# Two-layer trunk: convolution mixer, cross-attention, dense feed-forward, then expert feed-forward

A Trainium2 kernel in raw Bass, and a series of changes to it. Each change is traced through the code, then its result is given.

The kernel runs two layers over 256 tokens of width 1024: a mixer with pool, short-convolution and long-convolution groups, attention to a memory, then a dense feed-forward in layer 0 and a routed expert loop in layer 1. The sync engine streams weight pieces into seven `raw` buffers. ScalarE rounds each piece into one of three `w_hi` slots, VectorE writes the remainder to `w_lo`, and the tensor engine sums three products per piece in PSUM. The counts `raw_in`, `hi_done`, `lo_done` and `used` order that pipeline. Inside the mixer, ScalarE, VectorE and the tensor engine count their steps on `mix_act`, `mix_dve` and `mix_pe`, and a waiter finds its number from the position of a name in `MIX_ACT`, `MIX_DVE` or `MIX_PE`.

## The inputs

The reference program's inputs, by name, type and shape:

~~~text
x: float32 [1, 256, 1024]
mem: float32 [1, 256, 1024]
mix_norm_g: float32 [2, 1024]
w_in: float32 [2, 1024, 2176]
pool_w: float32 [2, 4, 64, 64]
pool_scale: float32 [2, 256]
sconv_w: float32 [2, 3, 384]
conf_w: float32 [2, 31, 384]
conf_b: float32 [2, 384]
conf_ln_g: float32 [2, 384]
conf_ln_b: float32 [2, 384]
group_norm_g: float32 [2, 1024]
w_out: float32 [2, 1024, 1024]
mem_norm_g: float32 [1024]
w_mem_kv: float32 [1024, 2048]
xattn_norm_g: float32 [2, 1024]
w_q: float32 [2, 1024, 1024]
w_o: float32 [2, 1024, 1024]
ffn_norm_g: float32 [2, 1024]
w_gu_dense: float32 [1, 1024, 5632]
w_down_dense: float32 [1, 2816, 1024]
w_router: float32 [1, 1024, 8]
w_gu_moe: float32 [1, 8, 1024, 7168]
w_down_moe: float32 [1, 8, 3584, 1024]
final_norm_g: float32 [1024]
~~~

## The kernel

This version passes the check below. Parts that the changes do not touch are left out, as marked.

~~~python
from contextlib import ExitStack
import concourse.bass as bass
from concourse import mybir
ALU = mybir.AluOpType
ACT = mybir.ActivationFunctionType
AX = mybir.AxisListType
F32 = mybir.dt.float32
F32R = mybir.dt.float32r
I32 = mybir.dt.int32
U32 = mybir.dt.uint32
P = 128
D = 1024
S = 256
NT = S // P
KD = D // P
EPS = 1e-6
NPOOL, NSC, NCONF = 2, 3, 3
NZ = NPOOL + 3 * NSC + 2 * NCONF
TAPS, SCTAPS = 31, 3
WINDOWS = (2, 4, 8, 16)
HEADS = 4
FF = 2816
NF = FF // 256
E = 8
FE = 3584
CE = FE // 512
SLOTS = 128
PIECE = 2048
RAW = 7
SPLIT = 3
AHEAD = SPLIT - 1
C_ID, C_ONE, C_TRI, C_IOTA, C_INV = 0, 128, 256, 384, 512
C_IOTA8 = C_INV + 2 * S
C_MEAN = C_IOTA8 + 8
C_ALL = C_MEAN + 128
ROWS = {}
# ... lines 37 to 41 left out
NROW = _at
NCW = TAPS * NCONF
WIN_CHUNKS = ((13, 4), (9, 4), (5, 4), (1, 4), (0, 1))
N_WIN, N_KV, N_SQ, N_FFN = 9, 8, 4, 3 * NF
# ... lines 46 to 58 left out
BASE = (layer_base(0), layer_base(1))
MOE0 = BASE[1]["end"][0]
NE_PIECE = 6 * CE
MIX_DVE = ("prod", "sconv_y", "pool_y", "y_sconv", "y_pool", "lo_pool", "lo_sconv", "conv", "centred",
           "scaled0", "scaled1", "scaled2", "lo_conf0", "lo_conf1", "lo_conf2")
MIX_ACT = ("sconv_sq", "sconv_sd", "pool_sq", "pool_sd", "hi_pool", "hi_sconv", "conf_sq", "conf_sd",
           "hi_conf0", "hi_conf1", "hi_conf2", "rms_sq", "rms_sd")
MIX_PE = ("pool", "sconv_ssq", "pool_ssq", "mean", "var", "rms_ssq")
CONV_PE = ((), (2,))
def step(steps, name, layer):
    return layer * len(steps) + steps.index(name) + 1
def ffn_piece(kind, j):
    if kind == "down":
        return 3 * (j + 1) + 1 if j < NF - 1 else 3 * NF - 1
    return (0 if j == 0 else 3 * j - 1) + (kind == "up")
def trunk(nc, x, mem, mix_norm_g, w_in, pool_w, pool_scale, sconv_w, conf_w, conf_b, conf_ln_g,
          conf_ln_b, group_norm_g, w_out, mem_norm_g, w_mem_kv, xattn_norm_g, w_q, w_o, ffn_norm_g,
          w_gu_dense, w_down_dense, w_router, w_gu_moe, w_down_moe, final_norm_g, table, out):
    with ExitStack() as ctx:
        def sb(name, shape, dt=F32, scope=ctx):
            return scope.enter_context(nc.sbuf_tensor(name, shape, dt))
        def sem(name):
            return ctx.enter_context(nc.semaphore(name))
# ... lines 82 to 155 left out
        bank = [ctx.enter_context(nc.psum_tensor(f"bank{i}", [P, 512], F32)) for i in range(8)]
# ... lines 157 to 165 left out
        hi_done = sem("hi_done")
        lo_done = sem("lo_done")
        used = sem("used")
        pair_free = [sem(f"pair_free{i}") for i in range(2)]
        s_x = [sem(f"x_in{t}") for t in range(NT)]
        s_mem, s_cst, s_rows, s_wr, s_pw = (sem(n) for n in ("mem_in", "cst_in", "rows_in", "wr_in", "poolw_in"))
        conf_silu = sem("conf_silu")
        group_a, out_half = sem("out_pool_sconv"), sem("out_first_half")
        diags, conv_pe, conv_act = sem("diags"), sem("conv_pe"), sem("conv_act")
        squared, res_added = sem("squared"), sem("res_added")
        s_gain0, s_gain = sem("first_gain_in"), sem("gain_in")
        eps_set = sem("eps_set")
        pads = sem("pads_zeroed")
        bd_zero = sem("pool_bd_zeroed")
# ... lines 180 to 202 left out
        def kn(w, rows0, nk, c0, n):
            return w[rows0:rows0 + nk * P, c0:c0 + n].rearrange("(k p) n -> p k n", p=P)
# ... lines 205 to 235 left out
        EP = expert_pieces()
# ... lines 237 to 243 left out
        DENSE = list(dense_stream())
        SIZES = [s.shape[1] * s.shape[2] for s in DENSE]
        def load(sp, q, src, raw_free):
# ... lines 247 to 249 left out
            dst = raw[q % RAW][:, 0:nk * n].rearrange("p (k n) -> p k n", k=nk)
            sp.dma_start(dst, src).then_inc(raw_in[q % RAW], 16)
        def split_hi(act, q, n=PIECE, it=None):
            landed, left = 16 * (q // RAW + 1), q - SPLIT + 1
# ... lines 254 to 257 left out
            else:
                act.wait_ge(raw_in[q % RAW], it * (16 * NE_PIECE // RAW) + landed)
                act.wait_ge(used, it * NE_PIECE + left)
            nc.scalar.activation(w_hi[q % SPLIT][:, 0:n], raw[q % RAW][:, 0:n], ACT.Copy).then_inc(hi_done, 1)
        def split_lo(dve, q, n=PIECE, it=None):
            dve.wait_ge(hi_done, q + 1 if it is None else it * NE_PIECE + (q + 1))
            nc.vector.tensor_tensor(w_lo[q % SPLIT][:, 0:n], raw[q % RAW][:, 0:n],
                                    w_hi[q % SPLIT][:, 0:n].bitcast(F32), ALU.subtract).then_inc(lo_done, 1)
        block = ctx.enter_context(nc.Block())
        @block.sync
# ... lines 268 to 300 left out
        def _(pool):
# ... lines 302 to 304 left out
            def load_gain(n):
                pool.wait_ge(norm_x, 4 * n)
                pool.dma_start(gain[:, :], gains[n].partition_broadcast(P)
                               if len(gains[n].shape) == 1 else gains[n].broadcast_to([P, D])).then_inc(s_gain, 16)
            nc.gpsimd.memset(pool_bd[:, :, :], 0.0).then_inc(bd_zero, 1)
            for name, src in (("pool_scale", pool_scale), ("conf_b", conf_b), ("conf_ln_g", conf_ln_g),
                              ("conf_ln_b", conf_ln_b), ("group_norm_g", group_norm_g)):
                src = src.rearrange("l (b p) -> (l b) p", p=P)
                pool.dma_start(rows[ROWS[name]:ROWS[name] + src.shape[0], 0, :], src).then_inc(s_rows, 16)
            src = sconv_w.rearrange("l k (b p) -> (l k b) p", p=P)
            pool.dma_start(rows[ROWS["sconv_w"]:ROWS["sconv_w"] + src.shape[0], 0, :], src).then_inc(s_rows, 16)
            for layer in range(2):
                src = conf_w[layer].rearrange("k (b p) -> (k b) p", p=P)
                pool.dma_start(rows[0:NCW, 1 + layer, :], src).then_inc(s_rows, 16)
            for t in (hpad, upad, spad):
                nc.gpsimd.memset(t[:, :, :], 0.0)
# ... lines 321 to 323 left out
            nc.gpsimd.memset(win16[:, :], 0.0).then_inc(pads, 1)
            pool.wait_ge(bd_zero, 1)
            for layer in range(2):
                for g in range(4):
                    h = P // 2 * (g % 2)
                    pool.dma_start(pool_bd[h:h + P // 2, layer * NPOOL + g // 2, h:h + P // 2],
                                   pool_w[layer, g]).then_inc(s_pw, 16)
            pool.dma_start(wr[:, :, :], w_router[0].rearrange("(k p) e -> p k e", p=P)).then_inc(s_wr, 16)
            pool.wait_ge(pads, 1)
            load_gain(1)
            steps = [0]
            def link(ins):
                steps[0] += 1
                ins.then_inc(pchain, 1)
                pool.wait_ge(pchain, steps[0])
            pool.wait_ge(s_cst, 16)
            for layer in range(2):
                if layer:
                    load_gain(5)
                n0 = BASE[layer]["win"][1]
                for n in (n0 + 3, n0 + 4):
                    pool.wait_ge(pair_free[n % 2], n // 2 + 1)
                H = 16
                link(nc.gpsimd.tensor_tensor(win2[:, :, H:], upad[:, :, H:], upad[:, :, H - 1:H - 1 + S], ALU.add))
# ... lines 348 to 365 left out
        def _(act):
            act.dma_start(cst[:, :], table).then_inc(s_cst, 16)
            act.dma_start(gain[:, :], mix_norm_g[0:1, :].broadcast_to([P, D])).then_inc(s_gain0, 16)
            def preload(function):
                nc.scalar.activation(small[:, 40:41], eps_col, function)
            qn = [0]
            def hi_upto(q):
                while qn[0] <= q and qn[0] < MOE0:
                    split_hi(act, qn[0], SIZES[qn[0]])
                    qn[0] += 1
            def norm(n, src=res, landed=None, done=False):
                for c in range(2):
                    if landed is None and not done:
                        act.wait_ge(res_added, 2 * (n - 2) + c + 1)
                    elif landed is not None and c == 0:
                        act.wait_ge(landed, 16)
                    cols = slice(c * 512, (c + 1) * 512)
                    nc.scalar.activation(xn[:, 0, cols], src[:, 0, cols], ACT.Square,
                                         accum_out=part[:, 0, c:c + 1]).then_inc(squared, 1)
                preload(ACT.Sqrt)
                act.wait_ge(norm_ss, n + 1)
                nc.scalar.activation(sd, ss, ACT.Sqrt, scale=1.0 / D, bias=eps_col).then_inc(norm_sd, 1)
            def norm_split(n):
                for g in range(2):
                    for t in range(NT):
                        act.wait_ge(norm_t, 4 * n + 2 * g + t + 1)
                        nc.scalar.activation(act_hi[:, 4 * g:4 * g + 4, t * P:(t + 1) * P],
                                             bank[4 + 2 * g + t][:, :].rearrange("p (k s) -> p k s", k=4),
                                             ACT.Copy).then_inc(norm_hi, 1)
            act.wait_ge(eps_set, 1)
            norm(0, landed=s_x[0])
            for layer in range(2):
                q0, n0 = BASE[layer]["win"]
                norm_i = 0 if layer == 0 else 4
                if layer:
                    norm(4)
                norm_split(norm_i)
                taps_made = [0]
                def diagonals(n):
                    b, = CONV_PE[layer]
                    for k in range(taps_made[0], min(taps_made[0] + n, TAPS)):
                        if k == 0:
                            act.wait_ge(mix_dve, step(MIX_DVE, "prod", layer))
                        col = NROW + layer * NCW + k * NCONF + b
                        nc.scalar.activation(diag[k], ident, ACT.Copy, scale=par[:, col:col + 1]).then_inc(diags, 1)
                        taps_made[0] += 1
                for c, (b0, nb) in enumerate(WIN_CHUNKS):
                    n = n0 + c
                    last = q0 + (2 * c + 1 if c < 4 else 8)
                    hi_upto(last + AHEAD)
                    act.wait_ge(used, last + 1)
                    lo_bank, hi_bank = pair[n % 2]
                    if c == 0:
                        nc.scalar.activation(z[:, b0, :], lo_bank[:, 0:S], ACT.Copy)
                        nc.scalar.activation(z[:, b0 + 1, :], lo_bank[:, S:2 * S], ACT.Sigmoid)
                        nc.scalar.activation(z[:, b0 + 2:b0 + 4, :], hi_bank[:, :].rearrange("p (b s) -> p b s", s=S),
                                             ACT.Sigmoid).then_inc(pair_free[n % 2], 1)
                    elif c == 3:
                        nc.scalar.activation(upad[:, 1, 16:], lo_bank[:, 0:S], ACT.Copy)
                        nc.scalar.activation(z[:, b0 + 1, :], lo_bank[:, S:2 * S], ACT.Copy)
                        nc.scalar.activation(z[:, b0 + 2:b0 + 4, :], hi_bank[:, :].rearrange("p (b s) -> p b s", s=S),
                                             ACT.Copy).then_inc(pair_free[n % 2], 1)
                    elif nb == 4:
                        nc.scalar.activation(z[:, b0:b0 + 2, :], lo_bank[:, :].rearrange("p (b s) -> p b s", s=S),
                                             ACT.Copy)
                        nc.scalar.activation(z[:, b0 + 2:b0 + 4, :], hi_bank[:, :].rearrange("p (b s) -> p b s", s=S),
                                             ACT.Copy).then_inc(pair_free[n % 2], 1)
                    else:
                        nc.scalar.activation(upad[:, 0, 16:], lo_bank[:, 0:S], ACT.Copy).then_inc(pair_free[n % 2], 1)
                    if c == 0:
                        act.wait_ge(pads, 1)
# ... lines 437 to 442 left out
                def d(name):
                    act.wait_ge(mix_dve, step(MIX_DVE, name, layer))
                def pe_(name):
                    act.wait_ge(mix_pe, step(MIX_PE, name, layer))
                def sconv_squares():
                    d("sconv_y")
                    nc.scalar.activation(z_sq[:, 2:5, :], z[:, 2:5, :], ACT.Square).then_inc(mix_act, 1)
                def sconv_root():
                    pe_("sconv_ssq")
                    nc.scalar.activation(stat[:, 4, :], bank[4][:, 0:S], ACT.Sqrt, scale=1.0 / 384,
                                         bias=eps_col).then_inc(mix_act, 1)
                def pool_squares():
                    d("pool_y")
                    nc.scalar.activation(z_sq[:, 0:2, :], z[:, 0:2, :], ACT.Square).then_inc(mix_act, 1)
                def pool_root():
                    pe_("pool_ssq")
                    nc.scalar.activation(stat[:, 3, :], bank[5][:, 0:S], ACT.Sqrt, scale=1.0 / 256,
                                         bias=eps_col).then_inc(mix_act, 1)
                if layer == 0:
                    norm_split(1)
                    q0, n0 = BASE[0]["kv"]
                    for c in range(4):
                        n = n0 + c
                        hi_upto(q0 + 2 * c + 1 + AHEAD)
                        if c == 2:
                            sconv_root()
                            pool_squares()
                        act.wait_ge(used, q0 + 2 * c + 2)
                        if c < 2:
                            for i in range(2):
                                ins = nc.scalar.activation(kT[:, 4 * c + 2 * i:4 * c + 2 * i + 2, :],
                                                           pair[n % 2][i][:, :].rearrange("p (b s) -> p b s", s=S),
                                                           ACT.Copy)
                        else:
                            for t in range(NT):
# ... lines 478 to 486 left out
                    hi_upto(BASE[layer]["wout"][0] + SPLIT - 1)
                    sconv_squares()
                    preload(ACT.Sqrt)
                    sconv_root()
                    pool_squares()
                    pool_root()
                q0, n0 = BASE[layer]["wout"]
                for name, b0, b1 in (("pool", 0, 2), ("sconv", 2, 5)):
                    d("y_" + name)
                    nc.scalar.activation(act_hi[:, b0:b1, :], z[:, b0:b1, :], ACT.Copy).then_inc(mix_act, 1)
                for b in CONV_PE[layer]:
                    cb = ROWS["conf_b"] + layer * NCONF + b
                    act.wait_ge(conv_pe, 1)
                    nc.scalar.activation(z[:, 11 + b, :], bank[7][:, 0:S], ACT.Identity,
                                         bias=par[:, cb:cb + 1]).then_inc(conv_act, 1)
                hi_upto(q0 + 4)
                preload(ACT.Sqrt)
                d("centred")
                nc.scalar.activation(z_sq[:, 5:8, :], conf, ACT.Square).then_inc(mix_act, 1)
                pe_("var")
                nc.scalar.activation(stat[:, 1, :], bank[5][:, 0:S], ACT.Sqrt, scale=1.0 / 384,
                                     bias=eps_col).then_inc(mix_act, 1)
                preload(ACT.Silu)
                for b in range(NCONF):
                    g, bb = (par[:, ROWS[name] + layer * NCONF + b:ROWS[name] + layer * NCONF + b + 1]
                             for name in ("conf_ln_g", "conf_ln_b"))
                    d(f"scaled{b}")
                    nc.scalar.activation(z[:, 11 + b, :], z[:, 11 + b, :], ACT.Silu, scale=g,
                                         bias=bb).then_inc(conf_silu, 1)
                for b in range(NCONF):
                    gg = ROWS["group_norm_g"] + layer * KD + 5 + b
                    act.wait_ge(conf_silu, layer * NCONF + b + 1)
                    nc.scalar.activation(act_hi[:, 5 + b, :], z[:, 11 + b, :], ACT.Copy,
                                         scale=par[:, gg:gg + 1]).then_inc(mix_act, 1)
                nc.scalar.activation(z_sq[:, 5:8, :], conf, ACT.Square).then_inc(mix_act, 1)
                preload(ACT.Sqrt)
                pe_("rms_ssq")
                nc.scalar.activation(group_sd, bank[4][:, 0:NT], ACT.Sqrt, scale=1.0 / 384,
                                     bias=eps_col).then_inc(mix_act, 1)
                hi_upto(q0 + N_SQ - 1 + AHEAD)
                norm_i += 2 if layer == 0 else 1
# ... lines 528 to 547 left out
                for h in range(0, HEADS, 2):
                    act.wait_ge(pt, layer * HEADS + h + 1)
                    nc.scalar.activation(z[:, 8 + 2 * h:10 + 2 * h, :],
                                         bank[4 + h][:, :].rearrange("p (b s) -> p b s", s=S),
                                         ACT.Copy).then_inc(pt_even, 1)
                for h in range(HEADS):
                    act.wait_ge(attn_o, layer * HEADS + h + 1)
                    nc.scalar.activation(act_hi[:, 2 * h:2 * h + 2, :],
                                         bank[4 + h][:, :].rearrange("p (b s) -> p b s", s=S),
                                         ACT.Copy).then_inc(o_hi, 1)
                q0, n0 = BASE[layer]["wo"]
                hi_upto(q0 + N_SQ - 1 + AHEAD)
# ... lines 560 to 562 left out
                if layer == 0:
                    q0, n0 = BASE[0]["ffn"]
                    for j in range(NF):
# ... lines 566 to 568 left out
                        if j >= 2:
                            act.wait_ge(f_prod, j - 1)
                        nc.scalar.activation(f_sil[j % 2][:, :], pair[j % 2][0][:, :], ACT.Silu).then_inc(f_silu, 1)
                        hi_upto(g + 1 + AHEAD)
                        act.wait_ge(f_prod, j + 1)
                        if j >= 2:
                            act.wait_ge(used, q0 + ffn_piece("down", j - 2) + 1)
                        nc.scalar.activation(f_hi[j % 2][:, :], f_a[j % 2][:, :], ACT.Copy).then_inc(f_ahi, 1)
                    hi_upto(q0 + N_FFN - 1 + AHEAD)
            act.wait_ge(s_wr, 16)
            nc.scalar.activation(wr_hi[:, :, :], wr[:, :, :], ACT.Copy).then_inc(wr_split, 1)
            act.wait_ge(logits, NT)
            nc.scalar.activation(tok_hi[:, :, :], xn[:, :, :], ACT.Copy).then_inc(tok_split, 1)
            act.wait_ge(margins, 1)
            nc.scalar.activation(ex[:, :, :], diff[:, :, :], ACT.Exp).then_inc(r_exp, 1)
            for i in range(AHEAD):
                split_hi(act, MOE0 + i)
            def gather_hi(r):
                for b in range(2):
                    act.wait_ge(gathered, r * 2 + (b + 1))
                    nc.scalar.activation(xe_hi[:, 4 * b:4 * b + 4, :], pair[1][b][:, :].rearrange("p (k s) -> p k s", k=4),
                                         ACT.Copy).then_inc(xe_hi_done, 1)
            gather_hi(0)
            act.wait_ge(routed, 1)
            n_pass = act.value_load(passes[0:1, 0:1], min_val=1, max_val=2)
            with act.Fori(0, n_pass) as ps:
                with act.Fori(0, E) as e:
                    it = ps * E + e
                    before = it * NE_PIECE
                    def hi(i0, i1):
                        for i in range(i0, i1):
                            split_hi(act, MOE0 + i, it=it)
                    def silu(c):
                        act.wait_ge(used, before + (MOE0 + (0 if c == 0 else 6 * c - 2) + 2))
                        nc.scalar.activation(sil[c % 2][:, :], pair[c % 2][0][:, :], ACT.Silu).then_inc(m_sil, 1)
                    def a_split(c):
                        act.wait_ge(m_tr, it * CE + (c + 1))
                        if c >= 2:
                            act.wait_ge(used, before + (MOE0 + 6 * (c - 1) + 4))
                        else:
                            act.wait_ge(used, before + MOE0)
                        nc.scalar.activation(a_hi[c % 2][:, :], bank[6 + c % 2][:, :], ACT.Copy).then_inc(m_ahi, 1)
                    hi(2, 4)
                    silu(0)
# ... lines 613 to 628 left out
        def _(dve):
            steps = [0]
            def done(ins):
                steps[0] += 1
                ins.then_inc(chain, 1)
                return steps[0]
            def link(ins):
                dve.wait_ge(chain, done(ins))
            qn = [0]
            def lo_upto(q):
                while qn[0] <= q and qn[0] < MOE0:
                    split_lo(dve, qn[0], SIZES[qn[0]])
                    qn[0] += 1
# ... lines 642 to 646 left out
            def norm(n, src=res, landed=None):
                if landed is not None:
                    dve.wait_ge(landed, 16)
                    for c in range(2):
                        last = square(src, c)
                    dve.wait_ge(chain, last)
                dve.wait_ge(squared, 2 * n + 2)
                nc.vector.tensor_tensor(ss, part[:, :, 0], part[:, :, 1], ALU.add).then_inc(norm_ss, 1)
                dve.wait_ge(norm_sd, n + 1)
                link(nc.vector.reciprocal(rstd, sd))
                if n == 0:
                    dve.wait_ge(s_gain0, 16)
                else:
                    dve.wait_ge(s_gain, 16 * n)
                for c in range(2):
                    cols = slice(c * 512, (c + 1) * 512)
                    for t in range(NT):
                        nc.vector.scalar_tensor_tensor(out=xn[:, t, cols], in0=src[:, t, cols], scalar=rstd[:, t:t + 1],
                                                       in1=gain[:, cols], op0=ALU.mult,
                                                       op1=ALU.mult).then_inc(norm_x, 1)
            def norm_split(n):
                for g in range(2):
                    for t in range(NT):
                        i = 2 * g + t
                        dve.wait_ge(norm_hi, 4 * n + i + 1)
                        dst = act_lo[:, 4 * g:4 * g + 4, t * P:(t + 1) * P]
                        nc.vector.tensor_tensor(dst, bank[4 + i][:, :].rearrange("p (k s) -> p k s", k=4),
                                                act_hi[:, 4 * g:4 * g + 4, t * P:(t + 1) * P].bitcast(F32),
                                                ALU.subtract).then_inc(norm_lo, 1)
            def chunk_out(n):
                dve.wait_ge(pair_free[n % 2], n // 2 + 1)
# ... lines 678 to 694 left out
            for layer in range(2):
# ... lines 696 to 703 left out
                if layer == 0:
# ... lines 705 to 707 left out
                    nc.vector.tensor_copy(par[:, NROW:NROW + NCW], bank[4][:, P:P + NCW])
                    nc.vector.tensor_copy(par[:, NROW + NCW:], bank[4][:, 2 * P:2 * P + NCW]).then_inc(par_c, 1)
                lo_upto(q0 + 3 + AHEAD)
                chunk_out(n0)
                chunk_out(n0 + 1)
                dve.wait_ge(pads, 1)
                dve.wait_ge(par_c, 1)
                ins = nc.vector.tensor_tensor(hpad[:, :, TAPS - 1:], conf, z[:, 14:17, :], ALU.mult)
                ins.then_inc(mix_dve, 1)
# ... lines 717 to 736 left out
                            yield
                conv_at = [0] * NCONF
                taps = conv_taps()
                def some_taps(n):
                    for _ in range(n):
                        next(taps, None)
                def pieces_with_taps(first, last, n):
                    for q in range(first, last + 1):
                        lo_upto(q + AHEAD)
                        some_taps(n)
                def a(name):
                    dve.wait_ge(mix_act, step(MIX_ACT, name, layer))
                def short_conv():
                    for n in (n0 + 2, n0 + 3):
                        chunk_out(n)
                    link(nc.vector.tensor_tensor(spad[:, :, SCTAPS - 1:], z[:, 8:11, :], z[:, 2:5, :], ALU.mult))
                    sc_at = [0] * NSC
                    for k in range(SCTAPS):
                        for b in range(NSC):
                            acc = z[:, 2 + b, :]
                            col = ROWS["sconv_w"] + (layer * SCTAPS + k) * NSC + b
                            w = par[:, col:col + 1]
                            if k == 0:
                                ins = nc.vector.tensor_scalar(acc, spad[:, b, k:k + S], w, None, ALU.mult)
                            else:
                                dve.wait_ge(chain, sc_at[b])
                                ins = nc.vector.scalar_tensor_tensor(out=acc, in0=spad[:, b, k:k + S], scalar=w,
                                                                     in1=acc, op0=ALU.mult, op1=ALU.add)
                            sc_at[b] = done(ins)
                    dve.wait_ge(chain, sc_at[-1])
                    nc.vector.tensor_tensor(z[:, 2:5, :], z[:, 2:5, :], z[:, 5:8, :], ALU.mult).then_inc(mix_dve, 1)
                def pool_y():
                    dve.wait_ge(mix_pe, step(MIX_PE, "pool", layer))
                    for b in range(NPOOL):
                        c = ROWS["pool_scale"] + layer * NPOOL + b
                        ins = nc.vector.tensor_scalar(z[:, b, :], bank[6][:, b * S:(b + 1) * S], par[:, c:c + 1],
                                                      None, ALU.mult)
                    ins.then_inc(mix_dve, 1)
                def normalised(sd_name, row, blocks):
                    a(sd_name)
                    link(nc.vector.reciprocal(stat[:, row, :], stat[:, row, :]))
                    for k in blocks:
                        c = ROWS["group_norm_g"] + layer * KD + k
                        ins = nc.vector.scalar_tensor_tensor(out=z[:, k, :], in0=z[:, k, :], scalar=par[:, c:c + 1],
                                                             in1=stat[:, row, :], op0=ALU.mult, op1=ALU.mult)
                    ins.then_inc(mix_dve, 1)
                pieces_with_taps(q0 + 4, q0 + 8, 8)
                if layer == 0:
                    norm_split(1)
                    short_conv()
                    q1, n1 = BASE[0]["kv"]
                    pieces_with_taps(q1, q1 + 5, 6)
                    pool_y()
                    normalised("sconv_sd", 4, (2, 3, 4))
                    pieces_with_taps(q1 + 6, q1 + 6, 4)
                    normalised("pool_sd", 3, (0, 1))
                    pieces_with_taps(q1 + 7, q1 + 7, 4)
                else:
                    short_conv()
                    lo_upto(BASE[layer]["wout"][0] + SPLIT - 1)
                    some_taps(8)
                    pool_y()
                    normalised("sconv_sd", 4, (2, 3, 4))
                    some_taps(3)
                    normalised("pool_sd", 3, (0, 1))
                q0, n0 = BASE[layer]["wout"]
                for name, b0, b1 in (("pool", 0, 2), ("sconv", 2, 5)):
                    a("hi_" + name)
                    nc.vector.tensor_tensor(act_lo[:, b0:b1, :], z[:, b0:b1, :],
                                            act_hi[:, b0:b1, :].bitcast(F32), ALU.subtract).then_inc(mix_dve, 1)
                for q in (q0 + 2, q0 + 3, q0 + 4):
                    lo_upto(q)
                    some_taps(4)
                some_taps(TAPS * NCONF)
                dve.wait_ge(mix_pe, step(MIX_PE, "mean", layer))
                nc.vector.tensor_tensor(conf, conf, bank[6][:, 0:S].rearrange("p (a s) -> p a s", a=1).broadcast_to(
                    [P, NCONF, S]), ALU.subtract).then_inc(mix_dve, 1)
                dve.wait_ge(group_a, layer + 1)
                for c in range(2):
                    n = n0 + c
                    cols = slice(c * 512, (c + 1) * 512)
# ... lines 818 to 869 left out
                for h in range(HEADS):
                    dve.wait_ge(o_hi, layer * HEADS + h + 1)
                    nc.vector.tensor_tensor(act_lo[:, 2 * h:2 * h + 2, :],
                                            bank[4 + h][:, :].rearrange("p (b s) -> p b s", s=S),
                                            act_hi[:, 2 * h:2 * h + 2, :].bitcast(F32), ALU.subtract).then_inc(o_lo, 1)
                add_chunks(*BASE[layer]["wo"])
                norm_i += 1
# ... lines 877 to 971 left out
                    def lo(i0, i1):
                        for i in range(i0, i1):
                            split_lo(dve, MOE0 + i, it=it)
                    def product(c):
                        dve.wait_ge(used, before + (MOE0 + (0 if c == 0 else 6 * c - 2) + 4))
                        dve.wait_ge(m_sil, it * CE + (c + 1))
                        nc.vector.tensor_tensor(prod[c % 2][:, :], pair[c % 2][1][:, :], sil[c % 2][:, :],
                                                ALU.mult).then_inc(m_prod, 1)
# ... lines 980 to 983 left out
                    def own_wait(k):
                        dve.wait_ge(loop_chain, it * own + k)
# ... lines 986 to 1036 left out
        def _(pe):
            mm = nc.tensor.matmul
            def norm_transpose(n):
                for g in range(2):
                    for t in range(NT):
                        pe.wait_ge(norm_x, 4 * n + 2 * g + t + 1)
                        for k in range(4):
                            kk = 4 * g + k
                            ins = nc.tensor.transpose(bank[4 + 2 * g + t][:, k * P:(k + 1) * P],
                                                      xn[:, t, kk * P:(kk + 1) * P], ident)
                        ins.then_inc(norm_t, 1)
            def take(q, nk, it=None):
                pe.wait_ge(lo_done, q + 1 if it is None else it * NE_PIECE + (q + 1))
                n = (SIZES[q] if q < MOE0 else PIECE) // nk
                return [w[q % SPLIT][:, 0:nk * n].rearrange("p (k n) -> p k n", k=nk) for w in (w_hi, w_lo)]
            def columns(q, banks, k0, nk, nb, first, last):
                hi, lo = take(q, nk)
                for b in range(nb):
                    dst = banks[b // 2][:, (b % 2) * S:(b % 2) * S + S]
                    cols = slice(b * P, (b + 1) * P)
                    for k in range(nk):
                        begin = first and k == 0 and b % 2 == 0
                        end = last and k == nk - 1
                        mm(dst, hi[:, k, cols], act_hi[:, k0 + k, :], start=begin, stop=False, skip_group_check=True)
                        mm(dst, hi[:, k, cols], act_lo[:, k0 + k, :], start=False, stop=False, skip_group_check=True)
                        ins = mm(dst, lo[:, k, cols], act_hi[:, k0 + k, :], start=False, stop=end,
                                 skip_group_check=True)
                ins.then_inc(used, 1)
            def tokens(q, banks, k0, first, last):
                hi, lo = take(q, 4)
                for t in range(NT):
# ... lines 1068 to 1073 left out
            def free_pair(n):
                if n >= 2:
                    pe.wait_ge(pair_free[n % 2], n // 2)
            def product(q0, n0, chunks, how, norm_i=None):
                for c in range(chunks):
                    n = n0 + c
                    free_pair(n)
                    for half in range(2):
                        q = q0 + 2 * c + half
                        if norm_i is not None and c == 0:
                            pe.wait_ge(norm_lo, 4 * norm_i + 2 * half + 2)
                        if how == "columns":
                            columns(q, pair[n % 2], 4 * half, 4, 4, half == 0, half == 1)
                        else:
                            tokens(q, pair[n % 2], 4 * half, half == 0, half == 1)
            pe.wait_ge(s_cst, 16)
            norm_transpose(0)
            for layer in range(2):
                norm_i = 0 if layer == 0 else 4
                if layer:
                    norm_transpose(4)
                q0, n0 = BASE[layer]["win"]
                product(q0, n0, 1, "columns", norm_i)
                if layer == 0:
                    pe.wait_ge(s_rows, 16 * 8)
                    nc.tensor.transpose(bank[4][:, 0:NROW], rows[0:NROW, 0, :], ident[0:NROW, 0:NROW])
                    nc.tensor.transpose(bank[4][:, P:P + NCW], rows[0:NCW, 1, :], ident[0:NCW, 0:NCW])
                    nc.tensor.transpose(bank[4][:, 2 * P:2 * P + NCW], rows[0:NCW, 2, :],
                                        ident[0:NCW, 0:NCW]).then_inc(par_t, 1)
                product(q0 + 2, n0 + 1, 3, "columns")
                free_pair(n0 + 4)
                columns(q0 + 8, pair[(n0 + 4) % 2], 0, KD, 1, True, True)
                def col_sum(dst, src, blocks, by=ones):
                    for i, b in enumerate(blocks):
                        ins = mm(dst, by, src[:, b, :], start=i == 0, stop=i == len(blocks) - 1)
                    ins.then_inc(mix_pe, 1)
                def pool_product():
                    pe.wait_ge(mix_pool, layer + 1)
                    pe.wait_ge(s_pw, 16 * 8)
                    for b in range(NPOOL):
                        ins = mm(bank[6][:, b * S:(b + 1) * S], pool_bd[:, layer * NPOOL + b, :], z[:, b, :],
                                 start=True, stop=True)
                    ins.then_inc(mix_pe, 1)
                def sconv_sum():
                    pe.wait_ge(mix_act, step(MIX_ACT, "sconv_sq", layer))
                    col_sum(bank[4][:, 0:S], z_sq, (2, 3, 4))
                def pool_sum():
                    pe.wait_ge(mix_act, step(MIX_ACT, "pool_sq", layer))
                    col_sum(bank[5][:, 0:S], z_sq, (0, 1))
                if layer == 0:
                    pe.wait_ge(par_c, 1)
                    norm_transpose(1)
                    q1, n1 = BASE[0]["kv"]
                    product(q1, n1, 2, "columns", 1)
                    pool_product()
                    sconv_sum()
                    product(q1 + 4, n1 + 2, 1, "tokens")
                    pool_sum()
                    product(q1 + 6, n1 + 3, 1, "tokens")
                else:
                    b, = CONV_PE[layer]
                    for k in range(TAPS):
# ... lines 1136 to 1143 left out
                def out_rows(q, at, blocks, n, first=False, last=False):
                    hi, lo = take(q, 2)
                    for c in range(2):
                        if first:
                            free_pair(n + c)
                        w = slice(c * 512, (c + 1) * 512)
                        for t in range(NT):
                            dst = pair[(n + c) % 2][t][:, :]
                            for i, k in enumerate(blocks):
                                ah, al = (x_[:, k, t * P:(t + 1) * P] for x_ in (act_hi, act_lo))
                                mm(dst, ah, hi[:, at + i, w], start=first and i == 0, stop=False)
                                mm(dst, ah, lo[:, at + i, w], start=False, stop=False)
                                ins = mm(dst, al, hi[:, at + i, w], start=False, stop=last and i == len(blocks) - 1)
                        if c == 0 and k == KD - 1:
                            ins.then_inc(out_half, 1)
                    return ins
                pe.wait_ge(mix_dve, step(MIX_DVE, "lo_pool", layer))
                out_rows(q0, 0, (0, 1), n0, first=True).then_inc(used, 1)
                pe.wait_ge(mix_dve, step(MIX_DVE, "lo_sconv", layer))
                out_rows(q0 + 1, 0, (2, 3), n0).then_inc(used, 1)
                pe.wait_ge(mix_dve, step(MIX_DVE, "conv", layer))
                if CONV_PE[layer]:
                    pe.wait_ge(conv_act, 1)
                col_sum(bank[6][:, 0:S], z, (11, 12, 13), cst[:, C_MEAN:C_MEAN + P])
                out_rows(q0 + 2, 0, (4,), n0, last=True).then_inc(group_a, 1)
                pe.wait_ge(mix_act, step(MIX_ACT, "conf_sq", layer))
                col_sum(bank[5][:, 0:S], z_sq, (5, 6, 7))
                pe.wait_ge(mix_dve, step(MIX_DVE, "lo_conf0", layer))
                out_rows(q0 + 2, 1, (5,), n0 + 2, first=True).then_inc(used, 1)
                pe.wait_ge(mix_act, step(MIX_ACT, "rms_sq", layer))
                for t in range(NT):
                    for b in (5, 6, 7):
# ... lines 1176 to 1178 left out
                pe.wait_ge(mix_dve, step(MIX_DVE, "lo_conf2", layer))
                out_rows(q0 + 3, 0, (6, 7), n0 + 2, last=True).then_inc(used, 1)
                norm_i += 2 if layer == 0 else 1
                norm_transpose(norm_i)
# ... lines 1183 to 1211 left out
                pe.wait_ge(norm_lo, 4 * (norm_i + 1))
                if layer == 0:
                    q0, n0 = BASE[0]["ffn"]
                    def down(j):
                        hi, lo = take(q0 + ffn_piece("down", j), 2)
                        pe.wait_ge(f_alo, j + 1)
                        for b in range(2):
                            for t in range(NT):
                                cols = slice(b * S + t * P, b * S + (t + 1) * P)
                                ah, al = f_hi[j % 2][:, cols], f_lo[j % 2][:, cols]
                                for c in range(2):
                                    dst = bank[4 + 2 * t + c][:, :]
                                    w = slice(c * 512, (c + 1) * 512)
                                    begin, end = j == 0 and b == 0, j == NF - 1 and b == 1
                                    mm(dst, ah, hi[:, b, w], start=begin, stop=False)
                                    mm(dst, ah, lo[:, b, w], start=False, stop=False)
                                    ins = mm(dst, al, hi[:, b, w], start=False, stop=end)
                        ins.then_inc(used, 1)
                    for j in range(NF):
# ... lines 1231 to 1250 left out
            mm(bank[6][:, 2 * E:3 * E], ones, mask[:, 0, :], start=True, stop=False)
            mm(bank[6][:, 2 * E:3 * E], ones, mask[:, 1, :], start=False, stop=True).then_inc(ranks, 1)
            def gather(r):
                pe.wait_ge(picked, r + 1)
# ... lines 1255 to 1262 left out
            def combine(r, t):
                cols = slice(t * P, (t + 1) * P)
                for b in range(2):
                    w = slice(b * 512, (b + 1) * 512)
                    mm(bank[6 + b][:, :], place[:, cols], y_hi[:, w], start=True, stop=False)
                    mm(bank[6 + b][:, :], place[:, cols], y_lo[:, w], start=False, stop=True).then_inc(combined, 1)
            pe.wait_ge(tok_split, 2)
            gather(0)
# ... lines 1271 to 1295 left out
                    def down(c):
                        pe.wait_ge(m_alo, it * CE + (c + 1))
                        for half in range(2):
                            hi, lo = take(MOE0 + (6 * c + 8 if c < CE - 1 else 6 * CE - 2) + half, 2, it)
                            for k in range(2):
                                b = 2 * half + k
                                ah, al = (x_[c % 2][:, b * P:(b + 1) * P] for x_ in (a_hi, a_lo))
                                for o in range(2):
                                    w = slice(o * 512, (o + 1) * 512)
                                    begin, end = c == 0 and b == 0, c == CE - 1 and b == 3
                                    mm(bank[4 + o][:, :], ah, hi[:, k, w], start=begin, stop=False)
                                    mm(bank[4 + o][:, :], ah, lo[:, k, w], start=False, stop=False)
                                    ins = mm(bank[4 + o][:, :], al, hi[:, k, w], start=False, stop=end)
                            ins.then_inc(used, 1)
# ... lines 1310 to 1343 left out
_INS = ['x', 'mem', 'mix_norm_g', 'w_in', 'pool_w', 'pool_scale', 'sconv_w', 'conf_w', 'conf_b', 'conf_ln_g',
        'conf_ln_b', 'group_norm_g', 'w_out', 'mem_norm_g', 'w_mem_kv', 'xattn_norm_g', 'w_q', 'w_o', 'ffn_norm_g',
        'w_gu_dense', 'w_down_dense', 'w_router', 'w_gu_moe', 'w_down_moe', 'final_norm_g']
_OUTS = [((1, S, D), 'float32')]
# ... lines 1348 to 1361 left out
def kernel(**inputs):
# ... lines 1363 to 1368 left out
    for name in _INS + ["table"]:
        a = constants(_np) if name == "table" else _np.ascontiguousarray(inputs[name])
        arrays[f"in_{name}_dram"] = a
        args.append(nc.dram_tensor(f"in_{name}_dram", a.shape, _mybir.dt.from_np(a.dtype), kind="ExternalInput").ap())
    for i, (shape, dtype) in enumerate(_OUTS):
        dt = _mybir.dt.from_np(_np.dtype(dtype))
        args.append(nc.dram_tensor(f"out_{i}_dram", shape, dt, kind="ExternalOutput").ap())
# ... lines 1376 to 1380 left out
~~~

## The check

Each version is built for the chip and then run in the instruction-level simulator with its race detector on. The run must end, and the outputs must be finite and agree with the reference within bounds. A version can fail by a data race (a PSUM bank conflict among them), a semaphore race, a deadlock, NaN or inf, wrong values, a read of memory that it has not written, or a refusal by the build. The simulator fills memory that was never written with NaN and refuses most reads of bytes that still belong to an earlier tile.

## Change 1, to the kernel above

~~~diff
--- before.py
+++ after.py
@@ -792,22 +792,22 @@
                     normalised("pool_sd", 3, (0, 1))
                     pieces_with_taps(q1 + 7, q1 + 7, 4)
                 else:
+                    pieces_with_taps(q0 + 4, q0 + 6, 8)
+                    pieces_with_taps(q0 + 7, q0 + 7, 4)
                     short_conv()
-                    lo_upto(BASE[layer]["wout"][0] + SPLIT - 1)
-                    some_taps(8)
+                    pieces_with_taps(q0 + 8, q0 + 8, 12)
                     pool_y()
                     normalised("sconv_sd", 4, (2, 3, 4))
-                    some_taps(3)
+                    some_taps(2)
                     normalised("pool_sd", 3, (0, 1))
                 q0, n0 = BASE[layer]["wout"]
                 for name, b0, b1 in (("pool", 0, 2), ("sconv", 2, 5)):
                     a("hi_" + name)
                     nc.vector.tensor_tensor(act_lo[:, b0:b1, :], z[:, b0:b1, :],
                                             act_hi[:, b0:b1, :].bitcast(F32), ALU.subtract).then_inc(mix_dve, 1)
-                for q in (q0 + 2, q0 + 3, q0 + 4):
-                    lo_upto(q)
-                    some_taps(4)
+                lo_upto(q0 + 2)
                 some_taps(TAPS * NCONF)
+                lo_upto(q0 + 3)
                 dve.wait_ge(mix_pe, step(MIX_PE, "mean", layer))
                 nc.vector.tensor_tensor(conf, conf, bank[6][:, 0:S].rearrange("p (a s) -> p a s", a=1).broadcast_to(
                     [P, NCONF, S]), ALU.subtract).then_inc(mix_dve, 1)
~~~

The VectorE stream reschedules layer 1's convolution taps around `short_conv` and `pool_y`, and regroups the `lo_upto` calls before the mean in both layers. Two things are to be checked: whether the taps drawn in layer 1 leave the `mix_dve` increments in `MIX_DVE` order, with `conv` after `lo_sconv`, and whether every `lo_done` that the tensor engine awaits comes from a `lo_upto` not itself blocked behind that engine.

`CONV_PE[1]` is `(2,)`, so in layer 1 VectorE has two blocks of 31 taps, 62 in all. Between the `lo_sconv` increment and the wait for `mean` stand only splits and tap draws, and the tensor engine forms `mean` after `conv`, so the generator itself increments for `conv` with its last tap. The shared `pieces_with_taps(q0 + 4, q0 + 8, 8)` still precedes the branch and draws 40. The first new line asks for 24 more, so the 62 taps are exhausted before `short_conv()`.

In layer 1 `mix_dve` therefore goes from 16 (`prod`) to 17 on `conv`. ScalarE's `sconv_squares` waits for `sconv_y`, 15 + 1 + 1 = 17, and reads `z[:, 2:5, :]`. `short_conv` then writes `acc`, `z[:, 2 + b, :]`, at `k == 0`, and nothing orders that write against the read.

At the second place, piece `q0 + 3` reuses the slot of `q0`, which the tensor engine releases after `lo_pool`, ahead of its `conv` wait. That place holds; the write to `z` stays unordered.

Verdict: it fails with a data race.

Result: the version failed with a data race.

~~~text
RaceCondition: Single-core race (core 0)
WRITE(z) without proper synchronization with prior op READ(z) which is Activation instruction #239, but this WRITE is only synchronized with Activation instructions through #229.
Prior Instruction I-1524 : ACT Activation wait:S[mix_dve]>=17 out=[dt.float32@xn_set+512:[[2048, 128], [1, 768]]] in=[dt.float32@z_set+512:[[4352, 128], [1, 768]], 0, 1, 0] func=ActivationFunctionType.Square  update:S[mix_act]++1
[cut]
~~~

## Change 2, to the kernel above

~~~diff
--- before.py
+++ after.py
@@ -806,7 +806,7 @@
                                             act_hi[:, b0:b1, :].bitcast(F32), ALU.subtract).then_inc(mix_dve, 1)
                 for q in (q0 + 2, q0 + 3, q0 + 4):
                     lo_upto(q)
-                    some_taps(4)
+                    some_taps(8)
                 some_taps(TAPS * NCONF)
                 dve.wait_ge(mix_pe, step(MIX_PE, "mean", layer))
                 nc.vector.tensor_tensor(conf, conf, bank[6][:, 0:S].rearrange("p (a s) -> p a s", a=1).broadcast_to(
~~~

The VectorE stream draws up to eight convolution taps instead of up to four after each of three `lo_upto` calls that precede the mean. Two things are to be checked: whether the last tap still falls between `lo_sconv` and `centred` in the `mix_dve` count in both layers, and whether the splits of pieces `q0 + 3` and `q0 + 4` can still complete with more taps issued ahead of them.

`CONV_PE[0]` is empty, so layer 0 has 3 × 31 = 93 taps on VectorE, and 40 + 36 + 4 + 4 = 84 are drawn ahead of the `lo_pool` and `lo_sconv` subtractions. Layer 1 leaves block 2 to the tensor engine: 62 taps, with 40 + 8 + 3 = 51 drawn earlier. The changed calls draw the remaining 9 as 8 + 1 and the remaining 11 as 8 + 3. Both layers run out after the `lo_sconv` increment and before the `mean` wait that precedes `centred`, so `conv` keeps its place in `MIX_DVE`.

The splits of `q0 + 3` and `q0 + 4` wait for `hi_done`, which ScalarE gives in `hi_upto(q0 + 4)`, ahead of `d("centred")`. With three slots, `q0 + 4` reuses the slot of `q0 + 1`, so `used` must cover `q0` and `q0 + 1`. The tensor engine issues those two `out_rows` calls after `lo_pool` and `lo_sconv` and before its own `conv` wait. Layer 1's diagonal products, which feed `conv_pe`, stand earlier still. The extra taps delay these splits without blocking them.

Verdict: it passes the check.

Result: the version passed the check.

## Change 3, to the kernel above

~~~diff
--- before.py
+++ after.py
@@ -1094,13 +1094,17 @@
                     norm_transpose(4)
                 q0, n0 = BASE[layer]["win"]
                 product(q0, n0, 1, "columns", norm_i)
+                product(q0 + 2, n0 + 1, 1, "columns")
                 if layer == 0:
                     pe.wait_ge(s_rows, 16 * 8)
                     nc.tensor.transpose(bank[4][:, 0:NROW], rows[0:NROW, 0, :], ident[0:NROW, 0:NROW])
                     nc.tensor.transpose(bank[4][:, P:P + NCW], rows[0:NCW, 1, :], ident[0:NCW, 0:NCW])
                     nc.tensor.transpose(bank[4][:, 2 * P:2 * P + NCW], rows[0:NCW, 2, :],
                                         ident[0:NCW, 0:NCW]).then_inc(par_t, 1)
-                product(q0 + 2, n0 + 1, 3, "columns")
+                product(q0 + 4, n0 + 2, 2, "columns")
+                if layer == 0:
+                    pe.wait_ge(par_c, 1)
+                    norm_transpose(1)
                 free_pair(n0 + 4)
                 columns(q0 + 8, pair[(n0 + 4) % 2], 0, KD, 1, True, True)
                 def col_sum(dst, src, blocks, by=ones):
@@ -1121,11 +1125,10 @@
                     pe.wait_ge(mix_act, step(MIX_ACT, "pool_sq", layer))
                     col_sum(bank[5][:, 0:S], z_sq, (0, 1))
                 if layer == 0:
-                    pe.wait_ge(par_c, 1)
-                    norm_transpose(1)
                     q1, n1 = BASE[0]["kv"]
-                    product(q1, n1, 2, "columns", 1)
+                    product(q1, n1, 1, "columns", 1)
                     pool_product()
+                    product(q1 + 2, n1 + 1, 1, "columns")
                     sconv_sum()
                     product(q1 + 4, n1 + 2, 1, "tokens")
                     pool_sum()
@@ -1154,7 +1157,9 @@
                                 mm(dst, ah, hi[:, at + i, w], start=first and i == 0, stop=False)
                                 mm(dst, ah, lo[:, at + i, w], start=False, stop=False)
                                 ins = mm(dst, al, hi[:, at + i, w], start=False, stop=last and i == len(blocks) - 1)
-                        if c == 0 and k == KD - 1:
+                        if k == 4:
+                            ins.then_inc(group_a, 1)
+                        elif c == 0 and k == KD - 1:
                             ins.then_inc(out_half, 1)
                     return ins
                 pe.wait_ge(mix_dve, step(MIX_DVE, "lo_pool", layer))
@@ -1165,7 +1170,7 @@
                 if CONV_PE[layer]:
                     pe.wait_ge(conv_act, 1)
                 col_sum(bank[6][:, 0:S], z, (11, 12, 13), cst[:, C_MEAN:C_MEAN + P])
-                out_rows(q0 + 2, 0, (4,), n0, last=True).then_inc(group_a, 1)
+                out_rows(q0 + 2, 0, (4,), n0, last=True)
                 pe.wait_ge(mix_act, step(MIX_ACT, "conf_sq", layer))
                 col_sum(bank[5][:, 0:S], z_sq, (5, 6, 7))
                 pe.wait_ge(mix_dve, step(MIX_DVE, "lo_conf0", layer))
@@ -1215,13 +1220,13 @@
                     def down(j):
                         hi, lo = take(q0 + ffn_piece("down", j), 2)
                         pe.wait_ge(f_alo, j + 1)
-                        for b in range(2):
+                        for c in range(2):
+                            w = slice(c * 512, (c + 1) * 512)
                             for t in range(NT):
-                                cols = slice(b * S + t * P, b * S + (t + 1) * P)
-                                ah, al = f_hi[j % 2][:, cols], f_lo[j % 2][:, cols]
-                                for c in range(2):
-                                    dst = bank[4 + 2 * t + c][:, :]
-                                    w = slice(c * 512, (c + 1) * 512)
+                                dst = bank[4 + 2 * t + c][:, :]
+                                for b in range(2):
+                                    cols = slice(b * S + t * P, b * S + (t + 1) * P)
+                                    ah, al = f_hi[j % 2][:, cols], f_lo[j % 2][:, cols]
                                     begin, end = j == 0 and b == 0, j == NF - 1 and b == 1
                                     mm(dst, ah, hi[:, b, w], start=begin, stop=False)
                                     mm(dst, ah, lo[:, b, w], start=False, stop=False)
~~~

The tensor stream reorders layer 0's products and transposes, moves the `group_a` increment into the column loop of `out_rows`, and reorders the loops of the dense `down`. Two things are to be checked: whether `dve.wait_ge(group_a, layer + 1)` implies that both column halves have finished in that layer, and whether VectorE issues the splits of pieces `q0 + 2` and `q0 + 3` before it waits for `par_t`.

`k == 4` holds in one call, `out_rows(q0 + 2, 0, (4,), n0, last=True)`. Its increment now sits inside `for c in range(2)`, so `group_a` rises by two in each layer, once per column half. VectorE waits once, with `dve.wait_ge(group_a, layer + 1)`, ahead of its loop over the chunks `n = n0 + c`.

In layer 0 the value 1 arrives with the last product of half 0. The three products of half 1 for `t == 0`, into `pair[(n + c) % 2][t]`, are issued after it. VectorE goes on to the half-1 chunk and reads that bank with nothing ordering it behind those writes. The Trainium skill's PSUM page states that two engines on one bank and quadrant collide, and that the hardware does not arbitrate. Layer 1's wait for 2 is already met by layer 0's two increments.

At the second place the tensor stream now takes `q0 + 2` and `q0 + 3` before the `par_t` transposes; VectorE's splits ahead of its `par` copies are not printed. The count on `group_a` is wrong regardless, so the bank conflict decides.

Verdict: it fails with a data race.

Result: the version failed with a data race.

~~~text
PsumBankConflict: PSUM bank conflict (core 0): DVE READ(bank0) and the earlier PE WRITE(bank0) both use PSUM bank 0, partitions 0-31, and nothing orders them: the earlier instruction is PE instruction #798 and engine DVE is only synchronized with PE instructions through #795. Two engines may not access one 2048-byte PSUM bank within the same 32-partition quadrant at the same time, reads included and whether or not their bytes overlap (here partitions 0-127 on PE and 0-127 on DVE): the bank is one single-ported RAM per partition and the hardware does not arbitrate. On trn2 the NEFF runs to completion and NRT reports TRAINIUM_NC_ERROR_TYPE_PSUM_COLLISION (NRT_EXEC_COMPLETED_WITH_ERR, code 1004), a colliding read can return corrupted data and a colliding Activation or DVE write is mostly dropped; measured for every pairing of a PE write, an Activation read or write and a DVE read or write in one block, clean across quadrants and across banks. Order the two with a semaphore wait, or put them on different banks. (neuron-cc's scheduler fences such pairs, in a pass concourse does not run; Tile serializes the accesses to each PSUM bank.)
[cut]
~~~

## Change 4, to the kernel above

~~~diff
--- before.py
+++ after.py
@@ -169,7 +169,6 @@
         pair_free = [sem(f"pair_free{i}") for i in range(2)]
         s_x = [sem(f"x_in{t}") for t in range(NT)]
         s_mem, s_cst, s_rows, s_wr, s_pw = (sem(n) for n in ("mem_in", "cst_in", "rows_in", "wr_in", "poolw_in"))
-        conf_silu = sem("conf_silu")
         group_a, out_half = sem("out_pool_sconv"), sem("out_first_half")
         diags, conv_pe, conv_act = sem("diags"), sem("conv_pe"), sem("conv_act")
         squared, res_added = sem("squared"), sem("res_added")
@@ -508,16 +507,12 @@
                                      bias=eps_col).then_inc(mix_act, 1)
                 preload(ACT.Silu)
                 for b in range(NCONF):
-                    g, bb = (par[:, ROWS[name] + layer * NCONF + b:ROWS[name] + layer * NCONF + b + 1]
-                             for name in ("conf_ln_g", "conf_ln_b"))
+                    g, bb, gg = (par[:, ROWS[name] + c:ROWS[name] + c + 1] for name, c in (
+                        ("conf_ln_g", layer * NCONF + b), ("conf_ln_b", layer * NCONF + b),
+                        ("group_norm_g", layer * KD + 5 + b)))
                     d(f"scaled{b}")
-                    nc.scalar.activation(z[:, 11 + b, :], z[:, 11 + b, :], ACT.Silu, scale=g,
-                                         bias=bb).then_inc(conf_silu, 1)
-                for b in range(NCONF):
-                    gg = ROWS["group_norm_g"] + layer * KD + 5 + b
-                    act.wait_ge(conf_silu, layer * NCONF + b + 1)
-                    nc.scalar.activation(act_hi[:, 5 + b, :], z[:, 11 + b, :], ACT.Copy,
-                                         scale=par[:, gg:gg + 1]).then_inc(mix_act, 1)
+                    nc.scalar.activation(z[:, 11 + b, :], z[:, 11 + b, :], ACT.Silu, scale=g, bias=bb)
+                    nc.scalar.activation(act_hi[:, 5 + b, :], z[:, 11 + b, :], ACT.Copy, scale=gg).then_inc(mix_act, 1)
                 nc.scalar.activation(z_sq[:, 5:8, :], conf, ACT.Square).then_inc(mix_act, 1)
                 preload(ACT.Sqrt)
                 pe_("rms_ssq")
~~~

The `conf_silu` semaphore is removed, and each block's Silu is followed directly by its scaled copy into `act_hi` in one loop. Two things are to be checked: whether each Copy is ordered after the Silu that writes `z[:, 11 + b, :]` on the same engine, and whether the Square into `z_sq[:, 5:8, :]` is ordered after all three Silu writes to `conf`.

Each pass of the new loop issues a Silu that writes `z[:, 11 + b, :]` and then a Copy that reads the same block. The Silu carries no increment, and no wait stands between the two. The only wait in the pass is `d(f"scaled{b}")`, which counts VectorE's `mix_dve` and is taken before the Silu, so it says nothing about the Silu's own completion.

Both run on ScalarE, but issue order on one queue does not make the written data visible. The Trainium skill's VectorE page reports stale same-engine reads, including a ScalarE accumulator output used as the next instruction's `scale`, and says that AWS's compiler treats a same-engine read-after-write as needing a semaphore. At `b == 0` in layer 0 the Copy into `act_hi[:, 5, :]` reads `z[:, 11, :]` with nothing ordering it behind the Silu.

The Square reads all of `conf`, blocks 11 to 13. Formerly the third `conf_silu` wait stood ahead of it; now no wait lies between the last Silu and the Square. That is a second fault of the same kind, but the first Copy comes earlier in the stream, so its unsynchronised read is met first.

Verdict: it fails with a data race.

Result: the version failed with a data race.

~~~text
RaceCondition: Single-core race (core 0)
READ(z) without proper synchronization with prior op WRITE(z) which is Activation instruction #71, but this READ is only synchronized with Activation instructions through #69.
Prior Instruction I-1165 : ACT Activation wait:S[mix_dve]>=10 out=[dt.float32@z_set+2816:[[4352, 128], [1, 256]]] in=[dt.float32@z_set+2816:[[4352, 128], [1, 256]], dt.float32@par_set+34:[[242, 128], [1, 1]], dt.float32@par_set+28:[[242, 128], [1, 1]], 0] func=ActivationFunctionType.Silu 
Current Instruction I-1166 : ACT Activation out=[dt.float32r@act_hi_set+1280:[[2048, 128], [1, 256]]] in=[dt.float32@z_set+2816:[[4352, 128], [1, 256]], 0, dt.float32@par_set+45:[[242, 128], [1, 1]], 0] func=ActivationFunctionType.Copy  update:S[mix_act]++1
~~~

## Change 5, on top of change 2

~~~diff
--- before.py
+++ after.py
@@ -169,7 +169,6 @@
         pair_free = [sem(f"pair_free{i}") for i in range(2)]
         s_x = [sem(f"x_in{t}") for t in range(NT)]
         s_mem, s_cst, s_rows, s_wr, s_pw = (sem(n) for n in ("mem_in", "cst_in", "rows_in", "wr_in", "poolw_in"))
-        conf_silu = sem("conf_silu")
         group_a, out_half = sem("out_pool_sconv"), sem("out_first_half")
         diags, conv_pe, conv_act = sem("diags"), sem("conv_pe"), sem("conv_act")
         squared, res_added = sem("squared"), sem("res_added")
@@ -508,16 +507,12 @@
                                      bias=eps_col).then_inc(mix_act, 1)
                 preload(ACT.Silu)
                 for b in range(NCONF):
-                    g, bb = (par[:, ROWS[name] + layer * NCONF + b:ROWS[name] + layer * NCONF + b + 1]
-                             for name in ("conf_ln_g", "conf_ln_b"))
+                    g, bb, gg = (par[:, ROWS[name] + c:ROWS[name] + c + 1] for name, c in (
+                        ("conf_ln_g", layer * NCONF + b), ("conf_ln_b", layer * NCONF + b),
+                        ("group_norm_g", layer * KD + 5 + b)))
                     d(f"scaled{b}")
-                    nc.scalar.activation(z[:, 11 + b, :], z[:, 11 + b, :], ACT.Silu, scale=g,
-                                         bias=bb).then_inc(conf_silu, 1)
-                for b in range(NCONF):
-                    gg = ROWS["group_norm_g"] + layer * KD + 5 + b
-                    act.wait_ge(conf_silu, layer * NCONF + b + 1)
-                    nc.scalar.activation(act_hi[:, 5 + b, :], z[:, 11 + b, :], ACT.Copy,
-                                         scale=par[:, gg:gg + 1]).then_inc(mix_act, 1)
+                    nc.scalar.activation(z[:, 11 + b, :], z[:, 11 + b, :], ACT.Silu, scale=g, bias=bb)
+                    nc.scalar.activation(act_hi[:, 5 + b, :], z[:, 11 + b, :], ACT.Copy, scale=gg).then_inc(mix_act, 1)
                 nc.scalar.activation(z_sq[:, 5:8, :], conf, ACT.Square).then_inc(mix_act, 1)
                 preload(ACT.Sqrt)
                 pe_("rms_ssq")
@@ -740,10 +735,10 @@
                 def some_taps(n):
                     for _ in range(n):
                         next(taps, None)
-                def pieces_with_taps(first, last, n):
+                def pieces_with_taps(first, last):
                     for q in range(first, last + 1):
                         lo_upto(q + AHEAD)
-                        some_taps(n)
+                        some_taps(8)
                 def a(name):
                     dve.wait_ge(mix_act, step(MIX_ACT, name, layer))
                 def short_conv():
@@ -780,17 +775,17 @@
                         ins = nc.vector.scalar_tensor_tensor(out=z[:, k, :], in0=z[:, k, :], scalar=par[:, c:c + 1],
                                                              in1=stat[:, row, :], op0=ALU.mult, op1=ALU.mult)
                     ins.then_inc(mix_dve, 1)
-                pieces_with_taps(q0 + 4, q0 + 8, 8)
+                pieces_with_taps(q0 + 4, q0 + 8)
                 if layer == 0:
                     norm_split(1)
                     short_conv()
                     q1, n1 = BASE[0]["kv"]
-                    pieces_with_taps(q1, q1 + 5, 6)
+                    pieces_with_taps(q1, q1 + 5)
                     pool_y()
                     normalised("sconv_sd", 4, (2, 3, 4))
-                    pieces_with_taps(q1 + 6, q1 + 6, 4)
+                    pieces_with_taps(q1 + 6, q1 + 6)
                     normalised("pool_sd", 3, (0, 1))
-                    pieces_with_taps(q1 + 7, q1 + 7, 4)
+                    pieces_with_taps(q1 + 7, q1 + 7)
                 else:
                     short_conv()
                     lo_upto(BASE[layer]["wout"][0] + SPLIT - 1)
~~~

The `conf_silu` semaphore is removed, with each Silu and its `act_hi` copy merged into one loop, and `pieces_with_taps` now asks for eight taps per piece at every call. Two things are to be checked: whether layer 0's last tap still comes after `lo_sconv` in the `mix_dve` order of `MIX_DVE`, and whether each Copy and the later Square are ordered after the Silu writes they read.

Layer 0 has `CONV_PE[0]` empty, so 3 × 31 = 93 taps. The `conv` increment comes from the tap generator with its last tap: only splits and draws stand between `lo_sconv` and the `mean` wait. VectorE now draws 40, then 6 × 8 = 48, which is 88. `pool_y()` and `normalised("sconv_sd", ...)` bring `mix_dve` to 4, and the next piece asks for 8 more. That passes 93, so `conv` makes the count 5, ahead of both `y_pool` and `lo_sconv`. In the version it starts from, the earlier draws total 84.

`step(MIX_DVE, "y_pool", 0)` is 5. ScalarE's `d("y_pool")` therefore passes on `conv`, and the Copy reads `z[:, 0:2, :]` while `normalised("pool_sd", 3, (0, 1))` has still to write blocks 0 and 1, unordered against it.

The merged loop holds a second fault. Each Silu carries no increment, and neither the Copy behind it nor the later Square has a wait that covers the Silu's write. ScalarE reaches the pool Copy before that loop, so the read of `z[:, 0:2, :]` is met first.

Verdict: it fails with a data race.

Result: the version failed with a data race.

~~~text
RaceCondition: Single-core race (core 0)
READ(z) without proper synchronization with prior op WRITE(z) which is DVE instruction #163, but this READ is only synchronized with DVE instructions through #161.
Prior Instruction I-2302 : DVE TensorScalarPtr wait:S[dve_chain]>=110 out=[dt.float32@z_set:[[4352, 128], [1, 256]]] in=[dt.float32@z_set:[[4352, 128], [1, 256]], dt.float32@par_set+40:[[242, 128], [1, 1]], dt.float32@stat_set+768:[[2048, 128], [1, 256]]] op0=AluOpType.mult reverse0=False op1=AluOpType.mult reverse1=False apply_transpose=False is_tensor_scalar_addr=False is_scalar_tensor_tensor=True is_tensor_tensor_scan=False negate_second_output=False 
[cut]
~~~
